# A change to a kernel

A Trainium2 kernel in Tile. Each change is traced through the code before it is run; then its result is given, and at the end why.

## The inputs

From the reference program:

~~~python
D_MODEL = 1024
BATCH = 1
SEQ = 512
DEPTH = 2
GRID_W = 64
CTX_LEN = 256
N_AB_LAYERS = (DEPTH + 1) // 2
N_C_LAYERS = DEPTH // 2
RW_HEADS = 8
RW_HEAD_DIM = 64
RW_DIM = RW_HEADS * RW_HEAD_DIM
DECAY_LORA = 64
ICLR_LORA = 64
GATE_LORA = 128
RW_COLS = 3 * RW_DIM + 2 * DECAY_LORA + 2 * ICLR_LORA + GATE_LORA
RW_SPLITS = (RW_DIM, 2 * RW_DIM, 3 * RW_DIM, 3 * RW_DIM + DECAY_LORA, 3 * RW_DIM + 2 * DECAY_LORA,
             3 * RW_DIM + 2 * DECAY_LORA + ICLR_LORA, 3 * RW_DIM + 2 * DECAY_LORA + 2 * ICLR_LORA)
LN_X_EPS = 64e-5
MLA_HEADS = 8
MLA_NOPE = 64
MLA_ROPE = 32
MLA_V = 64
MLA_QK = MLA_NOPE + MLA_ROPE
MLA_Q_RANK = 384
MLA_KV_RANK = 256
MLA_COLS = MLA_Q_RANK + MLA_KV_RANK + MLA_ROPE
AB_IN = RW_COLS + MLA_COLS
AB_OUT = RW_DIM + MLA_HEADS * MLA_V
GQA_HEADS = 16
GQA_KV_HEADS = 4
GQA_HEAD_DIM = 64
GQA_IN = (GQA_HEADS + 2 * GQA_KV_HEADS) * GQA_HEAD_DIM
N_EXPERTS = 16
N_GROUPS = 4
EXPERTS_PER_GROUP = N_EXPERTS // N_GROUPS
TOP_K = 2
~~~

## The kernel

This version passes the check below. Parts that the changes do not touch are left out, as marked.

~~~python
import numpy as np
from contextlib import ExitStack, nullcontext
import concourse.bass as bass
import concourse.tile as tile
from concourse import mybir
# ... lines 6 to 12 stand in the diff
class Plan:
    ENG={'tensor':'PE','vector':'DVE','scalar':'ACT','gpsimd':'POOL','sync':'SP'}
    class Eng:
        def __init__(self,plan,name): self.plan,self.name,self.real=plan,name,getattr(plan.nc,name)
        def __getattr__(self,m):
            f=getattr(self.real,m)
            if not callable(f): return f
            def call(*a,**k):
                if not self.plan.on: return f(*a,**k)
# ... lines 22 to 42 stand in the diff
        m=np.zeros(1,np.int64)
        for s,n in x.ap[1:]: m=(m[:,None]+s*np.arange(n)[None,:]).ravel() if s else m
# ... lines 45 to 50 stand in the diff
        for n,x in items:
            if not isap(x): continue
            (outs if n in ('0','out','accum_out') else ins).append(x)
        i=len(self.ops); deps=set(); mmul=m in ('matmul','transpose') and eng=='tensor'; dma=m=='dma_start'
        for x,w in [(x,False) for x in ins]+[(x,True) for x in outs]:
            if dma and x.tensor.name.startswith('in_'): continue
            if x.ap[0][0]==0 or (dma and not self.onchip(x)): nm,p0,p1,mk=x.tensor.name,0,1,1
            else: nm,p0,p1,mk=self.area(x)
            if not self.onchip(x): self.dram.add(nm)
            R=self.acc.setdefault(nm,[])
            for (j,q0,q1,mj,wj,pej) in R:
                if (w or wj) and not (w and wj and dma and nm in self.dram) and p0<q1 and q0<p1 and ((mk&mj) or (mmul and w and wj and pej)): deps.add(j)
            R.append((i,p0,p1,mk,w,mmul))
            if nm in self.prev:
                deps.update(self.users.get(self.prev[nm],()))
            self.users.setdefault(nm,set()).add(i)
        deps.discard(i)
        lh=k.get('lhsT'); sh=None
        if mmul:
            l=lh if lh is not None else a[1]; sh=(l.ap[0][1],)
        o=outs[0]; n=1
        for s,c in o.ap[1:]: n*=c
        nin=1
# ... lines 74 to 80 stand in the diff
        @property
        def ins(self): return self
    def onchip(self,x): return x.space!=DRAM
# ... lines 84 to 93 stand in the diff
            if 'scan' in m: return 0.1+n*0.0022
# ... lines 95 to 101 stand in the diff
        for s,c in o['a'][1].ap: b*=c
        row=4*min(self.row(x) for x in o['a'][:2])
        return b/(3.4e5 if row>=2048 else 2.4e5 if row>=1024 else 1e5)
# ... lines 105 to 110 left out
    def stop(self):
        self.on=False; ops=self.ops; N=len(ops)
        G=[]; gi=[0]*N; last=None
        for o in ops:
            key=(o['seg'],o['m'],o['sh'],o['n']) if o['eng']=='tensor' else None
            if key and last and last[0]==key and len(G[last[1]])<32 and not any(d>G[last[1]][0] and gi[d]!=last[1] for d in o['deps']): G[last[1]].append(o['i']); gi[o['i']]=last[1]; continue
            gi[o['i']]=len(G); G.append([o['i']])
# ... lines 118 to 125 stand in the diff
        order=[]; st=[k for k in range(len(G)) if nd[k]==0]; c=nd[:]
        while st:
            k=st.pop(); order.append(k)
# ... lines 129 to 131 left out
        assert len(order)==len(G),'groups wait for each other'
        bl=[0.0]*len(G)
        for k in reversed(order): bl[k]=lat[k]+max((bl[s] for s in succ[k]),default=0.0)
        import heapq
        ready={e:[] for e in self.ENG}; fut=[]; free={e:0.0 for e in self.ENG}; dfree=0.0; c=nd[:]; at=[0.0]*len(G); out=[]
        for k in range(len(G)):
            if c[k]==0: heapq.heappush(ready[eng[k]],(-bl[k],k))
        now=0.0; done=0; wake=[]
        while done<len(G):
            for e in self.ENG:
                while free[e]<=now and ready[e]:
# ... lines 143 to 149 stand in the diff
            if fut: nx.append(fut[0][0])
            while wake and wake[0]<=now: heapq.heappop(wake)
            if wake: nx.append(wake[0])
            if not nx: break
            now=max(now,min(nx))
            while fut and fut[0][0]<=now:
                _,k=heapq.heappop(fut)
                for s in succ[k]:
                    c[s]-=1
                    if c[s]==0: heapq.heappush(ready[eng[s]],(-bl[s],s))
        assert done==len(G)
        self.made=now; self.busy={e:sum(t[k] for k in range(len(G)) if eng[k]==e) for e in self.ENG}
        with self.tc.manual_schedule():
            for k in out:
                for i in G[k]: o=ops[i]; o['f'](*o['a'],**o['k'])
        self.ops=[]
MAGIC=0x5f3759df
def rsqrt(nc,sp,x,n,scale,eps,name,bufs=2,e=None):
    e=e or nc.vector
    v=sp.tile([128,n],F32,name=name+"v",bufs=bufs); y=sp.tile([128,n],F32,name=name+"y",bufs=bufs); t=sp.tile([128,n],F32,name=name+"t",bufs=bufs)
    nc.vector.tensor_scalar(v,x,scale,eps,op0=ALU.mult,op1=ALU.add)
    nc.vector.tensor_scalar(y.bitcast(I32),v.bitcast(I32),1,None,op0=ALU.logical_shift_right)
    nc.vector.tensor_scalar(y.bitcast(I32),y.bitcast(I32),-1,MAGIC,op0=ALU.mult,op1=ALU.add)
    for _ in range(3):
        e.tensor_tensor(t,y,y,ALU.mult)
        if e is nc.gpsimd:
            e.tensor_tensor(t,t,v,ALU.mult); e.tensor_scalar(t,t,-0.5,1.5,op0=ALU.mult,op1=ALU.add); e.tensor_tensor(y,t,y,ALU.mult)
        else:
            e.scalar_tensor_tensor(t,t,-0.5,v,op0=ALU.mult,op1=ALU.mult); e.scalar_tensor_tensor(y,t,1.5,y,op0=ALU.add,op1=ALU.mult)
# ... lines 179 to 187 stand in the diff
    def chm(nm): return both(nm,"chm",2)
    LM=[]; TP=[]; TQ=[]; TR=[]; Lb=[]; Tb=[]; RG={}
    def ring(nm,sh,n):
        R=RG.setdefault(nm,[[],0]); i=R[1]%n; R[1]+=1
        if i==len(R[0]): R[0].append((sa if sp is None else sp).tile(sh,F32,name=f"{nm}{i}"))
        return R[0][i]
    Dend=[None,None]; U_={}; seen=set()
    HS=[slice(0,64),slice(64,128)]
    win=lambda w,d: (w,[1,0,5,4,3,2][w])[d]
    chunk=lambda w,d,ci: (ci if d==0 else 1-ci)
    def addy(ps,ch):
        yv=y[:,:,ch*64:ch*64+64]; pv=ps
        if ch in seen: nc.vector.tensor_tensor(yv,pv,yv,ALU.add)
        else: nc.scalar.copy(yv,pv); seen.add(ch)
    def slots(bk,h,c,hp):
        return bk[HS[h],c,hp,h:h+2].rearrange("p a b -> p (a b)")
    def prep(w,d):
        sp=sa; pre=U_.setdefault(w,[])
        wn=win(w,d); t0=wn*128; V=nc.vector
        rkk=sp.tile([128,3,2,4,64],F32,name="rkk",bufs=1)
        nc.sync.dma_start(rkk,K['rkk'][:,:,wn*2:wn*2+2].rearrange("a p c h t -> p a c h t"))
        r,k,kk=rkk[:,0],rkk[:,1],rkk[:,2]
        T4=lambda nm,tag=None: sp.tile([128,2,4,64],F32,tag=tag or nm,name=nm,bufs=1)
        sgw=sp.tile([128,2,4,65],F32,tag="sg",name="sg",bufs=1); sg=vw(sgw,[[261,2],[65,4],[1,64]]); nc.vector.memset(vw(sgw,[[196,2],[65,4]],64),0.0)
        a=T4("a"); lora=((K['w2'],K['tw1'],K['w0h'],sg,d,big("psw")),(K['a2'],K['a1'],K['a0h'],a,1-d,big("psa")))
        for hp in range(4):
# ... lines 214 to 220 stand in the diff
        edge=lambda t,i: vw(t,[[65,4]],(0,324)[i])
        Dw=sp.tile([128,4],F32,name="Dw",bufs=4); De=sp.tile([128,4],F32,name="De",bufs=4)
        wide=lambda t,o,c=None,p=None: vw(t if p is None else t[p],[[260,2],[65,4],[1,64]] if c is None else [[65,4],[1,64]],o+260*(c or 0))
        nc.scalar.activation(E,Z,AF.Exp,scale=CDEC)
        En=T4("En"); nc.scalar.activation(En,wide(Z,1-d),AF.Exp,scale=-CDEC)
        nc.scalar.activation(Dw,edge(Z,d),AF.Exp,scale=-CDEC); nc.scalar.activation(De,edge(Z,1-d),AF.Exp,scale=CDEC)
        if Dend[d] is not None: V.tensor_tensor(Dw,Dw,Dend[d],ALU.mult)
        Dend[d]=De
        f1=lambda t: t.rearrange("p c h t -> p (c h t)")
        bb=T4("bb"); V.scalar_tensor_tensor(f1(bb),f1(a),1.0,f1(kk),op0=ALU.add,op1=ALU.mult)
        kd=T4("kd","sg")
        for hp in range(4): nc.scalar.activation(kd[:,:,hp,:],a[:,:,hp,:],AF.Identity,scale=K['ka2'][:,hp:hp+1],bias=K['ka1'][:,hp:hp+1])
        V.tensor_tensor(kd,kd,k,ALU.mult)
        ar=ring("AR",[128,2,3,4,64],6); bk=ring("BK",[128,2,4,3,64],2)
        for h,hs in enumerate(HS): V.scalar_tensor_tensor(ar[hs,:,h],kk[hs],-2.0,wide(E,d,None,hs),op0=ALU.mult,op1=ALU.mult)
        V.tensor_tensor(ar[:,:,2],r,wide(E,1-d),ALU.mult)
        V.tensor_tensor(bk[:,:,:,0],bb,En,ALU.mult)
        nc.scalar.copy(bk[:,:,:,2],bk[:,:,:,0])
        V.tensor_tensor(bk[:,:,:,1],kd,En,ALU.mult)
        q=T4("q","bb")
        V.tensor_tensor(q,r,kd,ALU.mult)
        psb=big("psb")
        for hp in range(4):
            nc.tensor.matmul(psb[32*hp:32*hp+32,0,:],lhsT=K['hselrk'][:,hp,:],rhs=q[:,:,hp,:],start=True,stop=True,skip_group_check=True,tile_position=(0,32*hp))
        V.tensor_tensor(bon[:,t0:t0+128],psb[:,0,:],bon[:,t0:t0+128],ALU.add)
        pre.append((wn,ar,bk,Dw))
        yield
# ... lines 248 to 280 left out
    def tload(w,ci,adr):
# ... lines 282 to 285 left out
        nc.vector.tensor_tensor(f(Ts),f(Ts),LM[0][HS[ci]],ALU.mult)
        nc.vector.memset(vw(Ts,[[17,16]]),1.0)
    def tinv(w):
        Ts=U_.pop((w,'T')); tmp=ring("tmp",[128,512],1); M=ring("tm",[128,64],1); V=nc.vector
        for q in (1,2):
            nr=3-q
            tv=vw(tmp,[[4,4],[q,nr],[1,q]])
            V.tensor_tensor(tv,vw(Ts,[[68,4],[16,nr],[0,q]],(q+1)*16+q),vw(Ts,[[68,4],[0,nr],[1,q]],q*16),ALU.mult)
            o=vw(Ts,[[68,4],[16,nr],[1,q]],(q+1)*16); V.tensor_tensor(o,o,tv,ALU.add)
        yield
        for n in (4,8):
            for i in range(8//n):
                o=i*136; t3=vw(tmp,[[n*n,n],[n,n],[1,n]]); m=vw(M,[[n,n],[1,n]])
                V.tensor_tensor(t3,vw(Ts,[[16,n],[0,n],[1,n]],o+16*n),vw(Ts,[[0,n],[1,n],[16,n]],o),ALU.mult)
                V.tensor_reduce(m,t3,mybir.AxisListType.X,ALU.add)
                V.tensor_tensor(t3,vw(Ts,[[16,n],[0,n],[1,n]],o+17*n),vw(M,[[0,n],[1,n],[n,n]]),ALU.mult)
                V.tensor_reduce(vw(Ts,[[16,n],[1,n]],o+16*n),t3,mybir.AxisListType.X,ALU.add)
            yield
        for ci in range(2):
            nc.sync.dma_start(blocks(TR[ci]),Ts[HS[ci]])
            for h,hs in enumerate(HS):
                nc.sync.dma_start(TQ[ci][hs,0:4],half(TR[ci],h,0,4)); nc.sync.dma_start(TP[ci][hs,4:8],half(TR[ci],h,4,4))
        yield
    def tmat(w,ci):
        Ad=U_[w,ci][0]; P,Q=TP[ci],TQ[ci]; f=lambda t: t.rearrange("p a b -> p (a b)")
        Aoff=sp.tile([128,2,4,2,64],F32,name="Aoff",bufs=1); ZZ=Aoff.rearrange("p d a b t -> p (d a b t)").rearrange("p (i d a t) -> p i d a t",i=2,d=2,a=4)
        for d in range(2): nc.vector.tensor_tensor(Aoff[:,d],vw(Ad[:,d],[[64,4],[0,2],[1,64]]),vw(K['moff'][d],[[0,4],[64,2],[1,64]]),ALU.mult)
        nc.vector.transpose(f(P[:,0:4]),f(Q[:,0:4])); nc.vector.transpose(f(Q[:,4:8]),f(P[:,4:8]))
        psG=bigm("psG")
        for d in range(2): mm(psG[:,d],lambda h,hp: Aoff[:,d,hp,h,:],lambda h,hp: Q[:,4*d+hp,:])
        L=Lb[0]
        for h,hs in enumerate(HS): nc.scalar.copy(L[hs,:,:,h],psG[hs])
        z=lambda d,hp: P[:,4*d+hp,:]; T=Tb[ci]; td=P.rearrange("p (d h) t -> p d h t",d=2)
# ... lines 319 to 330 stand in the diff
        nxs=U_.get((w+ci,1-ci,'S')); cs=[chunk(w,d,ci) for d in range(2)]
        if w+ci==0:
            for h,hs in enumerate(HS): nc.vector.memset(su[hs,:,h,0],0.0)
        psX=chm("cX")
        for d in range(2): mm(psX[:,d],lambda h,hp: pre[d][1][:,cs[d],h,hp,:],lambda h,hp: su[:,d,h,0,hp,:])
        X=sp.tile([128,2,4,64],F32,name="X",bufs=1); nc.scalar.copy(X,psX)
        yield
        psU=chm("cU")
        for d in range(2): mm(psU[:,d],lambda h,hp: T[:,d,hp,h,:],lambda h,hp: X[:,d,hp,:])
        for h,hs in enumerate(HS): nc.scalar.copy(su[hs,:,h,1],psU[hs])
        yield
        if nxs is not None:
            psS=chm("cS")
            for d in range(2):
                for hp in range(4):
                    for h,hs in enumerate(HS):
                        nc.tensor.matmul(psS[hs,d,hp,:],lhsT=bkt[:,d,hp,64*h:64*h+64],rhs=su[:,d,h,1,hp,:],start=True,stop=False,skip_group_check=True)
                        nc.tensor.matmul(psS[hs,d,hp,:],lhsT=ident[:,hs],rhs=su[:,d,h,0,hp,:],start=False,stop=True,skip_group_check=True)
            for h,hs in enumerate(HS):
                if ci==0: nc.scalar.copy(nxs[hs,:,h,0],psS[hs])
                else:
                    for d in range(2): nc.vector.tensor_tensor(nxs[hs,d,h,0],psS[hs,d],vw(U_[w+1][d][3][hs],[[1,4],[0,64]]),ALU.mult)
        psY=chm("cY")
        for h,hs in enumerate(HS):
            for i in range(8): d,hp=divmod(i,4); nc.tensor.matmul(psY[hs,d,hp,:],lhsT=su[hs,d,h,0,hp,:],rhs=pre[d][1][hs,cs[d],2,hp,:],start=i==0,stop=False,skip_group_check=True)
            for i in range(8): d,hp=divmod(i,4); hy=nc.tensor.matmul(psY[hs,d,hp,:],lhsT=su[:,d,h,1,hp,:],rhs=rb[:,d,h,hp,:],start=False,stop=True,skip_group_check=True)
# ... lines 357 to 359 left out
    def steps(j):
        w,ci=divmod(j,2)
        u=units(w,ci)
        if ci==0:
            yield next(u); yield next(u)
            yield from prep(w,1)
            yield from u
        elif w+1<W:
            yield next(u); yield next(u)
            yield from prep(w+1,0)
            yield from u
        else: yield from u
    def rwout(w,room):
# ... lines 373 to 377 left out
        sg=sp.tile([128,128],F32,name="sgw",bufs=2); nc.sync.dma_start(sg,K['sgd'][:,s])
        ps=ps_("rm"); nc.tensor.matmul(ps,lhsT=K['bo64'],rhs=yv,start=True,stop=True)
# ... lines 380 to 382 left out
        ps=ps_("rv")
        for q in range(4): nc.tensor.matmul(ps[32*q:32*q+32,0:128],lhsT=K['hs64'],rhs=sq[:,128*q:128*q+128],start=True,stop=True,skip_group_check=True,tile_position=(0,32*q))
        r=rsqrt(nc,sp,ps[:,0:128],128,1.0,64e-5,"ror",2)
        ps=ps_("rr")
# ... lines 387 to 389 left out
        for q in range(4): nc.scalar.activation(d[:,128*q:128*q+128],d[:,128*q:128*q+128],AF.Identity,scale=lnw[:,q:q+1],bias=lnb[:,q:q+1])
        ps=ps_("rb")
# ... lines 392 to 395 left out
        ps=ps_("rg")
        for q in range(4): nc.tensor.matmul(ps[:,128*q:128*q+128],lhsT=g2[:,128*q:128*q+128],rhs=sg,start=True,stop=True)
# ... lines 398 to 401 left out
        return (A[:,0:512],A[:,512:1024],B[:,0:512],B[:,512:1024]),lambda nm: big(nm).rearrange("p a b -> p (a b)"),sp
    def outs(ws,room):
        for w in ws: yield from rwout(w,room)
# ... lines 405 to 415 stand in the diff
        yield from merge(tmat(0,0),steps(2))
        for j in range(N):
            g=[chain(*divmod(j,2))]
            if j+1<N: g.append(then(*([tinv(j//2+1)] if j%2 else []),tmat(*divmod(j+1,2))))
            if j+3<N: g.append(steps(j+3))
            if j in FI: g.append(outs(FI[j],spare))
            yield from merge(*g[::-1])
    def early(ps):
        nonlocal psum
        psum=ps; lm=sa.tile([128,256],F32,name="lm"); LM.append(lm); l3=lm.rearrange("p (a b) -> p a b",a=16)
        nc.gpsimd.memset(lm,1.0); nc.gpsimd.affine_select(l3,l3,[[1,16],[-1,16]],ALU.is_ge,0.0,base=0,channel_multiplier=0)
        TP.append(sa.tile([128,8,64],F32,name="TP0")); nc.gpsimd.memset(TP[0],0.0)
        for i in range(2):
# ... lines 429 to 435 stand in the diff
        for L,nm,n in ((Lb,"L",1),(Tb,"T",2)): L.extend(sp.tile([128,2,4,2,64],F32,name=f"{nm}{len(L)}") for _ in range(n))
        for t in Lb+Tb: nc.gpsimd.memset(t,0.0)
        return thread(),tail
    return early,body
def merge(*gs):
    live=[[g,1.0,0.0] if not isinstance(g,tuple) else [g[0],float(g[1]),0.0] for g in gs]
    while live:
        t=min(live,key=lambda x: x[2])
        SEG[0]+=1
        try: next(t[0]); t[2]+=1.0/t[1]
        except StopIteration: live.remove(t)
        yield
def run_all(g):
    for _ in g: pass
class Lazy(dict):
    def __missing__(self,k):
        self[k]=self.make[k](); return self[k]
def masks():
# ... lines 454 to 462 left out
    out['ident']=np.eye(128,dtype=np.float32)
# ... lines 464 to 500 left out
def consts():
# ... lines 502 to 504 left out
    hs=np.zeros((128,32),np.float32)
# ... lines 506 to 523 left out
    K.ident=K.c['ident']
# ... lines 525 to 531 left out
        ps=pp()
# ... lines 533 to 544 left out
def ada_steps(nc,tc,K,lgs,D,sp,pp,last):
# ... lines 546 to 549 left out
    for i,(l,g,k,h) in enumerate(todo):
# ... lines 551 to 553 left out
        with tc.issue_after(last()) if last() is not None else nullcontext():
            for c in range(4):
                nc.tensor.matmul(ps[32*c:32*c+32,256*h:256*h+256],lhsT=K.sc[:,k,:],rhs=w[:,256*c:256*c+256],start=k+h==0,stop=k==7,skip_group_check=True,tile_position=(0,32*c))
        if i+2<len(todo): q.append(load(*todo[i+2]))
        yield
        if k+h==8:
            nc.vector.tensor_tensor(r,ps,r,ALU.add)
            pt=pp.tile([128,512],F32,tag="psa",name="pta",bufs=1)
            for j in range(4): nc.tensor.transpose(pt[:,128*j:128*j+128],r[:,128*j:128*j+128],K.ident)
            nc.scalar.copy(K.fm[l][:,16*g:16*g+16,:].rearrange("p (q j) c -> p q j c",q=4),
# ... lines 564 to 571 left out
def norm_T(tc,nc,K,A,B,tiles,seg,hi,lo,lf,pp):
    def tr():
        for k in range(8):
            for (c,t0,n) in seg:
                ps=pp()
                for j in range(n): nc.tensor.transpose(ps[:,128*j:128*j+128],tiles[t0+j][:,128*k:128*k+128],K.ident)
                (nc.scalar.copy if n>2 else nc.vector.tensor_copy)(lf[:,k,128*t0:128*(t0+n)],ps[:,:128*n])
    def mod():
        for k in range(8):
            for (c,t0,n) in seg:
                s=slice(128*t0,128*(t0+n))
                nc.scalar.activation(lf[:,k,s],lf[:,k,s],AF.Identity,scale=A()[:,k,c:c+1],bias=B()[:,k,c:c+1])
            split(nc,hi[:,k],lo[:,k],lf[:,k],nc.vector.tensor_copy,nc.vector.tensor_tensor)
            yield k
    return tr,mod
FB=3; LF=8; NQ=2
# ... lines 588 to 593 stand in the diff
        LT=slice(256,768); CX=slice(0,256); FT=(12,13,14,4,5,6,7,0,1,2,3,8,9,10,11)
        def load3(src,v=lambda t: t):
            w=v(sw.tile([128,8,128],F32,name="w",bufs=FB)); nc.sync.dma_start(w,src)
            W=[v(sw.tile([128,8,128],F32R,name="w"+x,bufs=FB)) for x in "hl"]; split(nc,*W,w,nc.scalar.copy,nc.vector.tensor_tensor)
# ... lines 598 to 600 left out
            return [[x[:,k] for x in W] for k0,n in ((0,3),(3,3),(6,2))
                    for W in (load3(D['w_mla'][half,:,k0:k0+n,:],lambda t: t.rearrange("p a b -> p (a b)")[:,:336*n].rearrange("p (k c) -> p k c",c=336)),) for k in range(n)]
        def inproj(W,p1,p2,ks):
            for ps,sl,n in ((p1,LT,512),(p2,CX,256)):
# ... lines 605 to 611 stand in the diff
            xn=[sx.tile([128,1024],F32,name=f"xn{i}") for i in range(6)]
            for i in range(6): nc.sync.dma_start(xn[i],D['xin'][128*i:128*i+128,:])
            xss=sx.tile([128,6],F32,name="xss")
            for i,x in enumerate(xn):
                nc.scalar.activation(xT.rearrange("p a b -> p (a b)")[:,1024*i:1024*i+1024],x,AF.Square,accum_out=xss[:,i:i+1])
            r=rsqrt(nc,sx,xss,6,1.0/1024,EPS,"xr",1)
            for i,x in enumerate(xn):
                if i%2: nc.scalar.activation(x,x,AF.Copy,scale=r[:,i:i+1])
                else: nc.vector.tensor_scalar(x,x,r[:,i:i+1],None,op0=ALU.mult)
            tr,mod=norm_T(tc,nc,K,lambda:A,lambda:B,xn,[(1,2,4),(0,0,2)],hi,lo,xT,pp)
            tr()
            last=ada(tc,nc,K,0,[0],D,ring,pq,sx)
            mkAB(nc,K,K.gp,0,1,8,0)
            A,B=K.AB[0,1]
            with tc.issue_after(last.ins): head=[(ft,load(ft),pp(),pp()) for ft in FT[:3]]
            for k in mod():
                for _,w,p1,p2 in head: inproj(w,p1,p2,(k,))
        with tc.tile_pool(reuse_waits="tile",name="fry",bufs=1) as sy:
            mu1=sy.tile([128,15],F32,name="mu1"); nc.vector.tensor_scalar(mu1,K.p['mu'],-1.0,1.0,op0=ALU.mult,op1=ALU.add)
            kh=sy.tile([128,4],F32,name="kh"); nc.vector.tensor_scalar(kh,K.p['kk'],0.5,None,op0=ALU.mult)
            muh=sy.tile([128,15],F32,name="muh"); nc.vector.tensor_scalar(muh,K.p['mu'],0.5,None,op0=ALU.mult)
            for fi,ft in enumerate(FT):
                if fi<3: _,_,p1,p2=head[fi]
                else:
                    W=load(ft); p1=pp(); p2=pp(); inproj(W,p1,p2,range(8))
                if fi==LF:
                    for t,n in ((w2,'w2'),(a2,'a2')): nc.sync.dma_start(t,D[n])
                pb=sy.tile([128,771],F32,name="pb",bufs=2)
                nc.gpsimd.memset(vw(pb,[[257,2]]),0.0); nc.gpsimd.memset(pb[:,770:771],0.0)
                nc.scalar.copy(pb[:,258:770],p1); nc.scalar.copy(pb[:,1:257],p2[:,:256])
                s=sy.tile([128,769],F32,name="s",bufs=2); nc.gpsimd.tensor_tensor(s,pb[:,0:769],pb[:,2:771],ALU.add)
                m=sy.tile([128,769],F32,name="m",bufs=2)
# ... lines 644 to 646 left out
                if ft>=12:
                    dst,fn=((tw1,AF.Tanh),(a1,AF.Copy),(None,AF.Sigmoid))[ft-12]
                    if dst is not None:
# ... lines 650 to 653 left out
                elif ft>=8:
                    hp=ft-8
                    for a,t0,n in segs: nc.scalar.dma_start(vD[:,hp,t0:t0+n],a)
                    Vs=sy.tile([128,6,2,64],F32,name="Vs",bufs=2)
                    for w0,wn,mo in ((0,2,0),(2,4,257)):
                        ps=pq()
                        for j in range(wn): nc.tensor.transpose(ps[:,128*j:128*j+128],m[:,mo+128*j:mo+128*j+128],K.ident)
                        for c in range(2):
                            for h in range(2):
                                o=Vs[64*h:64*h+64,w0:w0+wn,c,:]
                                i_=ps[64*c:64*c+64].rearrange("p (w x) -> p w x",x=128)[:,0:wn,64*h:64*h+64]
                                (nc.vector.tensor_copy if h else nc.scalar.copy)(o,i_)
                    nc.sync.dma_start(Vd[:,:,hp,:],Vs.rearrange("p w c i -> p (w c) i"))
                else:
                    hp=ft%4; ty=0 if ft<4 else 1
                    for a,t0,n in segs: nc.sync.dma_start(rkk[ty,:,t0//64:(t0+n)//64,hp,:],a.rearrange("p (c t) -> p c t",t=64))
                    if ty==1:
                        kq=K.p['kk'][:,hp:hp+1]
                        sq=sy.tile([128,769],F32,name="sq",bufs=2)
                        nc.scalar.activation(sq,m,AF.Square,scale=kq)
                        rn=sy.tile([128,769],F32,name="rn",bufs=2)
                        for c0,n in ((0,512),(512,257)):
                            ps=pq(); nc.tensor.matmul(ps[:,:n],lhsT=K.c['bones'],rhs=sq[:,c0:c0+n],start=True,stop=True)
                            nc.scalar.activation(rn[:,c0:c0+n],ps[:,:n],AF.Sqrt,bias=K.eps[:,1:2])
                        nc.vector.reciprocal(rn,rn)
                        nc.vector.scalar_tensor_tensor(rn,m,kh[:,hp:hp+1],rn,op0=ALU.mult,op1=ALU.mult)
                        for a,b,t0,n in ((0,256,0,256),(257,769,256,512)):
# ... lines 681 to 686 stand in the diff
                    for i in range(6):
                        ps=pq(); j=0
                        for k in range(8):
                            for a,b in ((hi,0),(hi,1),(lo,0)):
                                nc.tensor.matmul(ps[:,:336],lhsT=a[:,k,128*i:128*i+128],rhs=W[k][b],start=j==0,stop=j==23); j+=1
                        o=sy.tile([128,336],F32,name="pmo",bufs=2); nc.scalar.copy(o,ps[:,:336])
                        jk=sy.tile([128,336],F32,name="pmj",bufs=1)
# ... lines 694 to 700 stand in the diff
            nc.vector.tensor_tensor(K.ms[:,:,0:2],K.rq,K.rq,ALU.mult)
        pw.__exit__(None,None,None)
KB=3
MIXK=(4,5,6,0,1,2,3,7)
def rope_tables():
    half=8; out={}
    pos=np.arange(512); rc=np.stack([pos//64,pos%64])
    for nm,d in (('m',32),('g',64)):
        hh=d//4
        inv=(np.float32(10000.0)**(-np.arange(hh,dtype=np.float32)/np.float32(hh))).astype(np.float32)
# ... lines 711 to 717 left out
def pack_mid(I):
    f=np.float32; A=lambda x: np.ascontiguousarray(x,dtype=f); o={}
# ... lines 720 to 729 left out
def attention(nc,K,sp,psc,ppt,ppv,qt,prep,keys,v,nh,jobs,oT):
# ... lines 731 to 739 left out
            nm=sp.tile([128,1],F32,name="nm",bufs=8); i1=nc.vector.tensor_reduce(nm,ps[:,:n],X,ALU.max,negate=True)
# ... lines 741 to 746 left out
    def values(h,q0,nq,nk,PR):
# ... lines 748 to 755 left out
        T=turn(0); yield
        for kt in range(nk):
            N=turn(kt+1) if kt<nk-1 else None
# ... lines 759 to 769 left out
    def first(i,out):
# ... lines 771 to 785 left out
def mla(tc,nc,K,D,pm,oT,tail,mid):
    with tc.tile_pool(reuse_waits="tile",name="ml",bufs=1,side="right") as sp:
# ... lines 788 to 792 left out
        with tc.tile_pool(reuse_waits="tile",name="mlu",bufs=1) as su, tc.tile_pool(reuse_waits="tile",name="ro2",bufs=1,side="right") as sr, tc.tile_pool(reuse_waits="tile",name="mlp",bufs=1,space=PSUM) as pp_:
            pp=lambda nm,n: pp_.tile([128,512],F32,name=nm,bufs=n)
# ... lines 795 to 797 left out
            W={}
# ... lines 799 to 805 left out
            CS={}
            for nm,o in (('q',0),('k',128)):
                cg=su.tile([128,4,32],F32,name="cg"+nm); nc.gpsimd.tensor_tensor(cg,rp[:,:,0:32],vw(mg,[[0,4],[1,32]],o+64),ALU.mult)
                sg=su.tile([128,4,32],F32,name="sg"+nm); nc.gpsimd.tensor_tensor(sg,rp[:,:,32:64],vw(mg,[[0,4],[1,32]],o+96),ALU.mult)
# ... lines 810 to 813 left out
            def tile_(i):
                lat=i>=2; p=ps_[i]
# ... lines 816 to 847 left out
                for nm,x,o,n,dst in (('q',qf,64,8,qf),('k',p,640,1,kr)):
                    cg,sg,gr=CS[nm]; st=96 if n==8 else 0; xr=x[:,:,64:96] if n==8 else pr; dr=xr if n==8 else kr
# ... lines 850 to 867 left out
        with tc.tile_pool(reuse_waits="tile",name="mla",bufs=1) as sa, tc.tile_pool(reuse_waits="tile",name="msc",bufs=2,space=PSUM) as psc, tc.tile_pool(reuse_waits="tile",name="mpt",bufs=2,space=PSUM) as ppt, tc.tile_pool(reuse_waits="tile",name="mpv",bufs=2,space=PSUM) as ppv:
# ... lines 869 to 878 left out
            def prep(h,q0,nq,j):
                if (h,j)==(2,0): go(K.late)
                qh,ql=[sa.tile([96,256],F32R,name="q"+x,bufs=3) for x in "hl"]; kh,kl=kd[h]
                turned(qt,0,h,q0,nq,qh,ql,slice(0,128*nq)); yield
                def passes(qi):
                    s=slice(128*(qi-q0),128*(qi-q0)+128)
                    return [(qh[:,s],kh),(qh[:,s],kl),(ql[:,s],kh)]
                return passes
# ... lines 887 to 890 left out
def outload(nc,D,wname,sw):
    def load(u):
        P=[]
        for k2 in range(4):
            w=sw.tile([128,2,512],F32,name="w",bufs=2); nc.sync.dma_start(w,D[wname][u,:,2*k2:2*k2+2])
            P.append([sw.tile([128,2,512],F32R,name="w"+y,bufs=4) for y in "hl"]); split(nc,*P[-1],w,nc.scalar.copy,nc.vector.tensor_tensor)
# ... lines 897 to 925 left out
    for T in (6,4):
# ... lines 927 to 947 left out
def moe_rows(nc,K,D,l,make,cs):
    g=make("n"); nc.scalar.dma_start(g,bass.AP(tensor=D['n2row'].tensor,offset=D['n2row'].offset+1024*l,ap=[[0,128],[1,1024]]))
    R={}
    for c in cs:
        R[c]=[]
        for n,v in (("A",4),("B",3),("G",5)):
            t=make(f"{n}{c}"); rowb(nc,K,t.rearrange("p (a b) -> p a b",a=2),l,v,c); R[c].append(t)
        nc.vector.scalar_tensor_tensor(R[c][0],R[c][0],1.0,g,op0=ALU.add,op1=ALU.mult)
    return R
def moe_norm(nc,K,D,l,xs,streams,AB,h2d,sc,sp,pq):
    T=len(xs); st={}
    def first():
        rw=sp.tile([128,8,16],F32,name="rw"); nc.scalar.dma_start(rw,D['rw']); A,B=K.AB[l,2]
        ps=pq("prk",1); id4=K.ident; cs=sorted(AB); n=len(cs)
# ... lines 962 to 994 left out
def raw(nc,pool,src,tag="w",n=6):
    R=[]
# ... lines 997 to 1000 left out
def moe(tc,nc,K,D,l,xs,streams,AB,sc,wr,shared,S,N,h2d,Yd,wtab,side,free,pp,done,ahead):
    T=len(xs); NF=NE+S; NB=NF+MAXO
    with ExitStack() as st:
        pool=lambda nm,**k: st.enter_context(tc.tile_pool(reuse_waits="tile",name=nm+str(l),bufs=1,**k))
        sp,sw,sx=[pool(n,side=side) for n in ("mo","mw","mx")]
# ... lines 1006 to 1014 left out
        def load(R,n=0,first=False):
            P=[]
            for j,w in enumerate(R): P.append([sw.tile([128,1024],F32R,name="w"+y,bufs=8) for y in "hl"]); split(nc,*P[-1],w,nc.scalar.copy,(nc.gpsimd if (j<n if first else j>=6-n) else nc.vector).tensor_tensor)
            return P
        def mm(ps,a,b,first,last):
            for n,(x,y) in enumerate(((a[0],b[0]),(a[0],b[1]),(a[1],b[0]))): nc.tensor.matmul(ps,lhsT=x,rhs=y,start=first and n==0,stop=last and n==2)
# ... lines 1021 to 1031 left out
        def ffn(xT,P,emit,mid=lambda: None,hold=()):
# ... lines 1033 to 1050 left out
        def chain(items,plain,begin=lambda: None,at=None,hold=()):
# ... lines 1052 to 1054 left out
            for j,(_,ready) in enumerate(items):
                P,emit,end=ready(); now=xT
# ... lines 1057 to 1065 left out
        with tc.tile_pool(reuse_waits="tile",name=f"mr{l}",bufs=1) as sr:
            R=lambda nm,*sh: sr.tile([128,*sh],F32,name=nm)
# ... lines 1068 to 1095 left out
            hsel=V.tensor_tensor(sel[:,0:T],EE[:,0],EE[:,1],ALU.add)
# ... lines 1097 to 1109 left out
            io=C['io'][:,0:16]; nb=R("nb",16); nc_=sr.tile([128,16,T-1],F32,tag="gt",name="nc"); V.tensor_tensor(nc_,vw(cnt,[[1,16],[0,T-1]]),vw(C['nth'],[[0,16],[1,T-1]]),ALU.is_gt)
            V.tensor_reduce(nb,nc_,X,ALU.add)
            on=R("on",16); V.memset(on,1.0); pos=io; base=io; nl=nb; thr=None
            if S:
                hv=R("hv",16); V.memset(hv,0.0); V.tensor_scalar(hv[:,NS:16],cnt[:,NS:16],128.0,None,op0=ALU.is_gt)
                ch=R("ch",16); V.tensor_tensor_scan(ch,on,hv,0.0,ALU.mult,ALU.add)
                pos=R("pos",16); V.scalar_tensor_tensor(pos,ch,2.0,io,op0=ALU.mult,op1=ALU.subtract)
                V.tensor_scalar(pos,pos,ch[:,15:16],15.0,op0=ALU.subtract,op1=ALU.add); V.tensor_tensor(pos,pos,hv,ALU.mult)
                V.tensor_tensor(ch,io,ch,ALU.subtract); V.tensor_tensor(pos,pos,ch,ALU.add)
                base=R("base",16); V.tensor_scalar(base,pos,float(16-S),0.0,op0=ALU.subtract,op1=ALU.max); V.tensor_tensor(base,base,pos,ALU.add)
                V.scalar_tensor_tensor(hv,pos,float(16-S),hv,op0=ALU.is_ge,op1=ALU.mult)
                nl=R("nl",16); V.tensor_tensor(nl,nb,hv,ALU.subtract)
                thr=R("thr",16); V.tensor_scalar(thr,hv,128.0,128.0,op0=ALU.mult,op1=ALU.add)
            end=R("end",16); V.tensor_tensor_scan(end,on,nl,0.0,ALU.mult,ALU.add)
# ... lines 1124 to 1162 left out
        def share(i,end=lambda: None):
# ... lines 1164 to 1203 left out
                        s=slice(512*u,512*u+512); po=pp("py",2); nc.tensor.matmul(po,lhsT=oh,rhs=y[:,s],start=True,stop=True)
# ... lines 1205 to 1213 left out
        def put_on(j):
            nonlocal W,P
            with tc.issue_after(seen[HP].ins) if j<2 else nullcontext(),tc.issue_after(K.evac.ins) if j<2 else nullcontext(): P=load(W,PP if j==0 else PL if j==1 else P0 if S else P1,j==0)
            W=fetch(j+1)
# ... lines 1218 to 1226 left out
        W=wr[3] if len(wr)>2 else fetch(0)
# ... lines 1228 to 1234 left out
        def first():
# ... lines 1236 to 1252 left out
def gpart(nc,D,wr,u):
    R=[]
    for k2 in range(4):
        R.append(wr.tile([128,2,512],F32,tag="w",name="wg",bufs=6)); nc.sync.dma_start(R[-1],D['w_g'][u,:,2*k2:2*k2+2])
    return R
def gqa(tc,nc,K,D,xs,rn,wr,W2,oT,room,mid):
    X=mybir.AxisListType.X
    with tc.tile_pool(reuse_waits="tile",name="gq",bufs=1) as sp:
        qt=sp.tile([128,4,16,64],F32,name="qt"); kt_=sp.tile([128,6,4,64],F32,name="kt"); vv=sp.tile([128,6,4,64],F32,name="vv")
        with tc.tile_pool(reuse_waits="tile",name="gu",bufs=1) as su, tc.tile_pool(reuse_waits="tile",name="gp",bufs=5,space=PSUM) as pp_:
# ... lines 1263 to 1266 left out
            CS={}
            for nm,o in (('q',0),('k',128)):
                cg=su.tile([128,4,64],F32,name="cg"+nm); nc.gpsimd.tensor_tensor(cg,rp[:,:,0:64],vw(gg,[[0,4],[1,64]],o),ALU.mult)
                sg=su.tile([128,4,64],F32,name="sg"+nm); nc.gpsimd.tensor_tensor(sg,rp[:,:,64:128],vw(gg,[[0,4],[1,64]],o+64),ALU.mult)
                CS[nm]=(cg,sg)
            def load(R,n=4):
                P=[]
                for j,w in enumerate(R):
                    P.append([su.tile([128,2,512],F32R,name="w"+y,bufs=5) for y in "hl"]); split(nc,*P[-1],w,nc.scalar.copy,(nc.vector if j<n else nc.gpsimd).tensor_tensor)
                return P
            def project(u,i,P):
                lat=i>=2; ps=pp_.tile([128,512],F32,name="ps"); j=0
# ... lines 1279 to 1300 left out
            P=[]
# ... lines 1302 to 1331 left out
            for u in (0,1):
                P=load(gpart(nc,D,wr,u))
                if u:
                    R=room(); pt=lambda: pp_.tile([128,512],F32,name="pt",bufs=3)
# ... lines 1336 to 1338 left out
        with tc.tile_pool(reuse_waits="tile",name="gat",bufs=1) as sa, tc.tile_pool(reuse_waits="tile",name="gsc",bufs=2,space=PSUM) as psc, tc.tile_pool(reuse_waits="tile",name="gpt",bufs=2,space=PSUM) as ppt, tc.tile_pool(reuse_waits="tile",name="gpv",bufs=2,space=PSUM) as ppv:
# ... lines 1340 to 1342 left out
            def prep(h,q0,nq,j):
                if h not in qd: yield from queries_of(h,[sa.tile([128,512],F32R,name=f"qs{y}",bufs=2) for y in range(2)],pt)
                if (h,j)==(2,0):
                    with tc.issue_after(K.late[0].ins),tc.issue_after(K.late[1].ins): mid()
                ka,kb=kv[h//4]; q=qd[h]
                return lambda qi: [(q[:,128*(qi-2):128*(qi-2)+128],ka),(q[:,128*(qi-2):128*(qi-2)+128],kb)]
# ... lines 1349 to 1351 left out
    I={k:np.asarray(v) for k,v in I.items()}
# ... lines 1353 to 1355 left out
def program(tc,D,out):
    nc=Plan(tc,tc.nc)
    with tc.tile_pool(reuse_waits="tile",name="g",bufs=1) as gp, tc.tile_pool(reuse_waits="tile",name="dr",bufs=1,space=DRAM) as dp:
# ... lines 1359 to 1366 left out
        def pool(nm,side='left',**k):
            p=tc.tile_pool(reuse_waits="tile",name=nm,bufs=1,side=side,**k); return p,p.__enter__()
        close=lambda p: p.__exit__(None,None,None)
        py,gy=pool("gy"); y=gy.tile([128,4,768],F32,tag="y",name="y")
        p4,g4=pool("g4"); tw1=g4.tile([128,768],F32,name="tw1"); a1=g4.tile([128,768],F32,name="a1"); w2=g4.tile([128,512],F32,name="w2"); a2=g4.tile([128,512],F32,name="a2")
        c=K.c; RW=[]; pd,dp2=pool("rwd",space=DRAM); dp2=nc.pool(dp2)
        def early(psum):
            po,gro=pool("ro","right")
            bon=gro.tile([128,768],F32,name="bon"); nc.gpsimd.memset(bon,0.0)
            ro=gro.tile([128,1024],F32,name="roc"); nc.sync.dma_start(ro[:,0:512],D['sel2']); nc.sync.dma_start(ro[:,512:1024],D['g2'])
            bo=gro.tile([128,160],F32,name="bo64")
            for o,n,m in ((0,'bones',128),(128,'hsel',32)): nc.vector.tensor_scalar(bo[:,o:o+m],c[n],1.0/64,None,op0=ALU.mult)
            pa,sa=pool("rwa","right"); sa=nc.pool(sa)
            ph=sa.tile([128,24],F32,name="ph")
            for o,n,cc,x,z in ((0,'w0',8,0.5,0.0),(8,'a0',8,0.5,0.0),(16,'ka',4,0.5,0.0),(20,'ka',4,-0.5,1.0)):
                nc.vector.tensor_scalar(ph[:,o:o+cc],K.p[n],x,z,op0=ALU.mult,op1=ALU.add)
            hs=sa.tile([128,4,32],F32,name="hs"); nc.vector.tensor_tensor(hs,vw(K.c['hsel'],[[0,4],[1,32]]),vw(K.p['rk'],[[1,4],[0,32]]),ALU.mult)
            Q=dict(dp=dp2,rkk=rkk,Vd=Vd,tw1=tw1,a1=a1,w2=w2,a2=a2,w0h=ph[:,0:8].rearrange("p (d h)->p d h",d=2),a0h=ph[:,8:16].rearrange("p (d h)->p d h",d=2),
                ka2=ph[:,16:20],ka1=ph[:,20:24],hselrk=hs,ident=K.ident,smask=c['smask'],moff=[c['moff0'],c['moff1']],mstr=[c['mstr0'],c['mstr1']],minc=[c['minc0'],c['minc1']],
                vD=vD,sgd=sgd,lnw=K.p['lnw'],lnb=K.p['lnb'],sel2=ro[:,0:512],g2=ro[:,512:1024],bo64=bo[:,0:128],hs64=bo[:,128:160])
            first,body=rwkv(tc,nc,Q,y,bon,sa); RW.extend((po,pa,Q,body)); return first(psum)
        front(tc,nc,K,D,rkk,vD,pm,Vd,sgd,(tw1,a1,w2,a2),early); po,pa,Q,body=RW
        with tc.tile_pool(reuse_waits="tile",name="rwp",bufs=1) as sp, tc.tile_pool(reuse_waits="tile",name="rwps",bufs=1,space=PSUM) as pp:
            sp,pp=nc.pool(sp),nc.pool(pp); main,tail=body(sp,pp); nc.start()
# ... lines 1391 to 1395 left out
        W=[]
# ... lines 1397 to 1410 left out
        with tc.tile_pool(reuse_waits="tile",name="op",bufs=1) as sp:
# ... lines 1412 to 1433 left out
        p5,pw,oT,load,W=o1
        pr,gr=pool("wr1"); pr2,gr2=pool("mq1"); pt1,tg=pool("gt1"); ga=gates(nc,K,1,[1],tg); mo=moe_rows(nc,K,D,1,lambda n: gx.tile([128,1024],F32,tag={"n":"x0","A1":"mG0","B1":"x1","G1":"mG1"}[n],name="l"+n),(1,)); sc=gr.tile([128,4,4,4],F32,name="sc1")
        pn,nm=pool("nm1"); np1,npp1=pool("nmp1",space=PSUM); pq=lambda n,b: npp1.tile([128,512],F32,name=n,bufs=b)
        with tc.tile_pool(reuse_waits="tile",name="og",bufs=1) as sp:
# ... lines 1438 to 1454 left out
~~~

## The check

Each version is built for the chip and then run in the instruction-level simulator with its race detector on. The run must end, and the outputs must be finite and agree with the reference within bounds. A version can fail by a data race, a semaphore race, a deadlock, NaN or inf, wrong values, a read of memory that it has not written, or a refusal by the build. The simulator fills memory that was never written with NaN and refuses most reads of bytes that still belong to an earlier tile. Tile gives a tile its slot at its first write; tiles of one tag take their slots in the order in which the code first writes them, while other ready work may be reordered; a deadlock over slots is found when the kernel is built.

## Change 1, to the kernel above

~~~diff
--- before.py
+++ after.py
@@ -6,7 +6,7 @@
 F32=mybir.dt.float32; F32R=mybir.dt.float32r; I32=mybir.dt.int32
 AF=mybir.ActivationFunctionType; ALU=mybir.AluOpType
 PSUM=bass.MemoryType.PSUM; DRAM=bass.MemoryType.DRAM; SEG=[0]
-UE=3000; FI={9:(0,1),10:(3,)}; TL=((2,),(4,5))
+FI={9:(0,1),10:(3,4)}; TL=((2,),(5,))
 CDEC=float(np.exp(np.float64(-0.5)))
 def vw(ap, dims, off=0):
     return bass.AP(tensor=ap.tensor, offset=ap.offset+off, ap=[list(ap.ap[0])]+[list(d) for d in dims])
@@ -22,21 +22,20 @@
                 return self.plan.keep(self.name,m,f,a,k)
             return call
     class Pool:
-        def __init__(self,plan,pool): self.plan,self.pool=plan,pool
+        def __init__(self,plan,pool,bufs): self.plan,self.pool,self.bufs=plan,pool,bufs
         def tile(self,shape,dt,**k):
             t=self.pool.tile(shape,dt,**k)
-            if self.plan.on:
-                key=(id(self),k.get('tag') or k['name']); R=self.plan.slots.setdefault(key,[]); R.append(Plan.tid(t)); n=k.get('bufs',1)
-                if len(R)>n: self.plan.prev[R[-1]]=R[-1-n]
+            key=(id(self),k.get('tag') or k['name']); R=self.plan.slots.setdefault(key,[]); R.append(Plan.tid(t)); n=k.get('bufs',self.bufs)
+            if len(R)>n: self.plan.prev[R[-1]]=R[-1-n]
             return t
     def __init__(self,tc,nc):
-        self.tc,self.nc,self.on=tc,nc,False
+        self.tc,self.nc,self.on,self.slots,self.prev=tc,nc,False,{},{}
         for n in self.ENG: setattr(self,n,Plan.Eng(self,n))
     def __getattr__(self,n): return getattr(self.nc,n)
     @staticmethod
     def tid(x): return x.tensor.name
-    def pool(self,p): return Plan.Pool(self,p)
-    def start(self): self.on=True; self.ops=[]; self.slots={}; self.prev={}; self.acc={}; self.users={}; self.dram=set()
+    def pool(self,p,bufs=1): return Plan.Pool(self,p,bufs)
+    def start(self): self.on=True; self.ops=[]; self.acc={}; self.users={}; self.dram=set()
     @staticmethod
     def area(x):
         ps,pn=x.ap[0]; ps=max(ps,1); p0=x.offset//ps; f0=x.offset%ps
@@ -45,6 +44,7 @@
         m=np.unique(m)+f0; lo=int(m.min()); b=np.zeros(int(m.max())-lo+1,np.uint8); b[m-lo]=1
         return x.tensor.name,p0,p0+pn,int.from_bytes(np.packbits(b,bitorder='little').tobytes(),'little')<<lo
     def keep(self,eng,m,f,a,k):
+        x_r=lambda x: x.dtype==F32R
         isap=lambda x: hasattr(x,'tensor') and hasattr(x,'ap')
         outs=[]; ins=[]
         items=[(str(i),x) for i,x in enumerate(a)]+list(k.items())
@@ -74,7 +74,7 @@
         if ins:
             for s,c in ins[0].ap[1:]: nin*=c
         op=dict(i=i,eng=eng,m=m,f=f,a=a,k=k,deps=deps,seg=SEG[0],n=n,nin=nin,p=o.ap[0][1],sh=sh,out=o.tensor.name,psum=any(self.inpsum(x) for x in ins+outs))
-        op['t']=self.cost(op); self.ops.append(op)
+        op['r']=mmul and x_r(lh if lh is not None else a[1]); op['t']=self.cost(op); self.ops.append(op)
         return Plan.Later(op)
     class Later:
         def __init__(self,op): self.op=op
@@ -84,10 +84,11 @@
     def inpsum(self,x): return x.space==PSUM
     def cost(self,o):
         e,n,m=o['eng'],o['n'],o['m']
-        if m=='dma_start': return 0.06 if e=='sync' else 1.0
+        if m=='dma_start': return 0.06 if e=='sync' else 0.53
         if e=='tensor':
             if m=='transpose': return 0.109 if n>=128 else 0.07
             k=o['sh'][0]; c=0.072 if n<=64 else n*0.00168
+            if o['r']: return max(0.03,n*0.000444)
             if o['p']==32: return c*0.4
             return c*(0.34 if k==64 and n>64 else 1.0)
         if e=='vector':
@@ -95,7 +96,7 @@
             if m=='tensor_reduce': return 0.08+o['nin']*0.0012
             if m in ('tensor_scalar','tensor_copy','memset') and not o['psum']: return 0.08+n*0.0007
             return 0.1+n*0.00115
-        if e=='scalar': return 0.22+n*0.00076
+        if e=='scalar': return (0.3 if o['psum'] or m=='copy' else 0.38)+n*0.00055 if n>16 else 0.2
         return 0.9+n*0.002
     def wire(self,o):
         b=4
@@ -118,8 +119,8 @@
             if key: last=(key,len(G)-1)
         deps=[set(gi[d] for i in g for d in ops[i]['deps'])-{k} for k,g in enumerate(G)]
         eng=[ops[g[0]]['eng'] for g in G]; dma=[ops[g[0]]['m']=='dma_start' for g in G]
-        t=[sum(ops[i]['t'] for i in g) for g in G]; SEM=0.07
-        lat=[(2.2+self.wire(ops[g[0]])) if dma[k] else t[k]+(0.1 if eng[k]=='tensor' else 0)+SEM for k,g in enumerate(G)]
+        t=[sum(ops[i]['t'] for i in g) for g in G]; SEM=0.07; LAT=dict(sync=2.4,gpsimd=3.0)
+        lat=[(LAT[eng[k]]+self.wire(ops[g[0]])) if dma[k] else t[k]+(0.1 if eng[k]=='tensor' else 0)+SEM for k,g in enumerate(G)]
         succ=[[] for _ in G]; nd=[len(d) for d in deps]
         for k,d in enumerate(deps):
             for x in d: succ[x].append(k)
@@ -143,7 +144,7 @@
                     _,k=heapq.heappop(ready[e]); done+=1; out.append(k); at[k]=now
                     free[e]=now+t[k]; heapq.heappush(wake,free[e])
                     if dma[k]:
-                        b=self.wire(ops[G[k][0]]); dfree=max(dfree,now)+b; end=dfree+2.2
+                        b=self.wire(ops[G[k][0]]); dfree=max(dfree,now)+b; end=dfree+LAT[eng[k]]
                     else: end=now+lat[k]
                     heapq.heappush(fut,(end,k))
             nx=[]
@@ -179,9 +180,9 @@
     return y
 def rwkv(tc, nc, K, y, bon, sa):
     ident=K['ident']; W=6; NS=4; sp=pp=None; psum=None; last=[None]
-    def mm(ps,l,r):
+    def mm(ps,l,r,first=True):
         for hp in range(4):
-            for h,hs in enumerate(HS): last[0]=nc.tensor.matmul(ps[hs,hp,:],lhsT=l(h,hp),rhs=r(h,hp),start=True,stop=True,skip_group_check=True).ins
+            for h,hs in enumerate(HS): last[0]=nc.tensor.matmul(ps[hs,hp,:],lhsT=l(h,hp),rhs=r(h,hp),start=first,stop=True,skip_group_check=True).ins
     def big(nm): return psum(nm) if pp is None else pp.tile([128,4,128],F32,tag="big",name=nm,bufs=4)
     def both(nm,tag,n): return pp.tile([128,2,4,64],F32,tag=tag,name=nm,bufs=n)
     def bigm(nm): return both(nm,"bigm",1)
@@ -214,7 +215,7 @@
             for wt,x,_,_,g,ps in lora: nc.tensor.matmul(ps[:,hp,:],lhsT=wt[64*g:64*g+64,hp*128:(hp+1)*128],rhs=x[64*g:64*g+64,t0:t0+128],start=True,stop=True)
         for _,_,bias,o,_,ps in lora:
             for hp in range(4): nc.scalar.activation(o[:,:,hp,:],ps[:,hp,:].rearrange("p (c t) -> p c t",c=2),AF.Tanh,scale=0.5,bias=bias[:,d,hp:hp+1])
-        V.tensor_scalar(sg,sg,0.5,0.5,op0=ALU.mult,op1=ALU.add)
+        nc.scalar.activation(sg,sg,AF.Copy,scale=0.5,bias=0.5)
         Z=sp.tile([128,2,4,65],F32,name="Z0",bufs=1); E=sp.tile([128,2,4,65],F32,name="E0",bufs=1)
         for v,op in (((-1,259),ALU.subtract if d else ALU.add),((1,260),ALU.add if d else ALU.subtract)):
             V.tensor_tensor_scan(vw(Z,[[v[0],260]],v[1]),K['smask'],vw(sgw,[[v[0],260]],v[1]),0.0,ALU.mult,op)
@@ -319,12 +320,13 @@
         yield
         for i in range(3):
             psX=bigm("psX")
-            for d in range(2): mm(psX[:,d],lambda h,hp: L[:,d,hp,h,:],lambda h,hp: z(d,hp))
+            if i==2: nc.tensor.matmul(psX.rearrange("p d a t -> p (d a t)"),lhsT=ident,rhs=f(P),start=True,stop=False,skip_group_check=True)
+            for d in range(2): mm(psX[:,d],lambda h,hp: L[:,d,hp,h,:],lambda h,hp: z(d,hp),i<2)
             if i<2:
                 Z=ZZ[:,i]; nc.vector.tensor_tensor(Z,psX,td,ALU.add); z=lambda d,hp,Z=Z: Z[:,d,hp,:]
                 yield
             else:
-                for h,hs in enumerate(HS): nc.vector.tensor_tensor(T[hs,:,:,h],psX[hs],td[hs],ALU.add)
+                for h,hs in enumerate(HS): nc.scalar.copy(T[hs,:,:,h],psX[hs])
         yield
     def chain(w,ci):
         _,rb,bkt=U_.pop((w,ci)); su=U_.pop((w,ci,'S')); T=Tb[ci]; pre=U_[w]
@@ -405,11 +407,6 @@
     def tail(room): return merge(*[outs(ws,room) for ws in TL])
     def then(*gs):
         for g in gs: yield from g
-    def urgent(g,n):
-        while True:
-            with tc.high_priority(offset=n): x=next(g,g)
-            if x is g: return
-            yield
     def thread():
         N=2*W
         vload(0,0); vload(0,1)
@@ -429,7 +426,7 @@
             TR.append(K['dp'].tile([64,16,129],F32,name=f"tdr{i}"))
             for h,hs in enumerate(HS): nc.sync.dma_start(half(TR[i],h,0,8),TP[0][hs])
         TQ.append(sa.tile([128,8,64],F32,name="TQ0")); TP.append(sa.tile([128,8,64],F32,name="TP1")); TQ.append(sa.tile([128,8,64],F32,name="TQ1"))
-        yield from urgent(then(prep(0,0),steps(0),steps(1),tinv(0)),UE)
+        yield from then(prep(0,0),steps(0),steps(1),tinv(0))
     def body(s,p):
         nonlocal sp,pp
         sp,pp=s,p
@@ -588,6 +585,7 @@
 def front(tc,nc,K,D,rkk,vD,pm,Vd,sgd,lora,early):
     tw1,a1,w2,a2=lora
     with tc.tile_pool(reuse_waits="tile",name="fr",bufs=1) as sp, tc.tile_pool(reuse_waits="tile",name="frp",bufs=8-NQ,space=PSUM) as pp_, tc.tile_pool(reuse_waits="tile",name="frq",bufs=NQ,space=PSUM) as pq_:
+        pp_,pq_=nc.pool(pp_,8-NQ),nc.pool(pq_,NQ)
         pp=lambda: pp_.tile([128,512],F32,name="ps")
         pq=lambda: pq_.tile([128,512],F32,name="psq")
         hi=sp.tile([128,8,768],F32R,name="hhi"); lo=sp.tile([128,8,768],F32R,name="hlo")
@@ -605,7 +603,7 @@
                 for k in ks:
                     for j,(a,b) in enumerate(((W[0],hi),(W[0],lo),(W[1],hi))):
                         nc.tensor.matmul(ps[:,:n],lhsT=a[:,k,:],rhs=b[:,k,sl],start=k+j==0,stop=k==7 and j==2)
-        pw=tc.tile_pool(reuse_waits="tile",name="frw",bufs=1); sw=pw.__enter__()
+        pw=tc.tile_pool(reuse_waits="tile",name="frw",bufs=1); sw=nc.pool(pw.__enter__())
         with tc.tile_pool(reuse_waits="tile",name="frx",bufs=1) as sx:
             ring=lambda sh,nm: sx.tile(sh,F32,tag="adaw",name=nm,bufs=5)
             xT=sx.tile([128,8,768],F32,name="xT")
@@ -681,6 +679,7 @@
                             nc.sync.dma_start(rkk[2,:,t0//64:(t0+n)//64,hp,:],rn[:,a:b].rearrange("p (c t) -> p c t",t=64))
         WL=wlat(0)
         with tc.tile_pool(reuse_waits="tile",name="frz",bufs=1) as sy:
+            sy=nc.pool(sy)
             def latent():
                 for half in range(2):
                     W=WL if half==0 else wlat(1)
@@ -694,7 +693,7 @@
                         for a,b,c in (((0,336,0),) if half==0 else ((0,48,1),(48,304,2),(304,336,3))): nc.scalar.activation(jk[:,a:b],o[:,a:b],AF.Square,accum_out=K.ms[:,i,c:c+1])
                         nc.sync.dma_start(pm[128*i:128*i+128,336*half:336*half+336],o)
                         yield
-            run_all(merge(latent(),early(lambda nm: pp().rearrange("p (a b) -> p a b",a=4))))
+            nc.start(); run_all(merge(latent(),early(lambda nm: pp().rearrange("p (a b) -> p a b",a=4)))); nc.stop()
             t=sy.tile([128,6,2],F32,name="mst"); nc.vector.tensor_tensor(t[:,:,0],K.ms[:,:,0],K.ms[:,:,1],ALU.add); nc.vector.tensor_scalar(t[:,:,1],K.ms[:,:,2],1.5,None,op0=ALU.mult)
             r=rsqrt(nc,sy,t.rearrange("p i c -> p (i c)"),12,1.0/384,EPS,"rqa",1)
             nc.vector.tensor_copy(K.rq.rearrange("p i c -> p (i c)"),r)
~~~

### Trace

1. The diff, in order.
 - `UE` goes; `FI` and `TL` move window 4 from the tail to trip 10.
 - `Plan.Pool` gets `bufs` and always fills `slots`/`prev`, which `__init__` now creates and `start()` no longer clears.
 - `keep` stores `op['r']`; `cost`, `lat` and the DMA end time get new constants (`LAT`).
 - `mm` gets `first`.
 - In `prep`, `sg` moves from VectorE to ScalarE.
 - In `tmat` trip i=2, P is added by an identity matmul into `psX`; T is a ScalarE copy.
 - `urgent` goes.
 - In `front`, `pp_`, `pq_`, `sw`, `sy` are wrapped; `latent` and `early` run between `nc.start()` and `nc.stop()`.

2. Windows. `win` gives for w=0..5 the pairs (0,1),(1,0),(2,5),(3,4),(4,3),(5,2). Window 4 gets its d=0 share at w=4 and its d=1 share at w=3; window 3 likewise at 3 and 4. Step w=4 is trips j=8 and 9. `yield from merge(*g[::-1])` finishes trip 9 before trip 10 is recorded, so `outs((3,4))` reads y after both shares. Windows 0 and 1 end at j=3. Windows 2 and 5 end at j=11 and are left to the tail. `FI` and `TL` together name 0,1,3,4,2,5, each once. Two windows in sequence in one trip is what j=9 does with the same `spare`; the tail still merges two generators, each now one window long. Closed.

3. `Pool`. `k.get('tag') or k['name']` is now evaluated with the plan off too. The printed calls on wrapped pools (`ps`, `psq`, `w`, `"w"+x`, `pmo`, `pmj`, `mst`, and rsqrt's names) all carry a name. Defaults: `nc.pool(pp_,8-NQ)` is 6 and `nc.pool(pq_,NQ)` is 2, equal to the Tile pools' `bufs`. The others default to 1 with Tile `bufs=1`. Counts agree.

4. Does `prev` from before `start()` mislead? `users` is cleared in `start()`, so a predecessor whose uses were all emitted earlier adds no edge, and its uses precede in emitted order anyway. The important case is `WL=wlat(0)`, loaded with the plan off but read by recorded matmuls. It makes three `w`, three `wh` and three `wl` tiles with FB=3. `wlat(1)` makes three more; `prev` of each is the WL tile three back. Half 0's 6 trips of 24 matmuls are recorded as users before `wlat(1)` is called, so the new splits wait for them. Without the retained slots this edge would be missing; with them it is present. A wrapper whose `id` is reused only prepends old names; `R[-1-n]` still counts from the end. Closed.

5. Can reordering exceed the slots? Each tile's accesses depend on the recorded users of the tile n back, so at most one tile per residue modulo n is live. For psq, n=2: trip 2's group waits for trip 0's ScalarE copy and so on to half 1's trip 5. For pmj, n=1: each new tile waits for the former's Square users. `sgw` and `kd` share tag `sg`; the scans on `sgw` are recorded before `kd` is made. `bb` is read by `bk[:,:,:,0]` before `q` is made. No cycle.

6. Can groups form a cycle? A group appends only to the last tensor group and refuses a dependency recorded after its first member in another group. A dependency recorded earlier lies in a closed group. Acyclic.

7. DRAM hazard: `keep` drops write-after-write when both are DMAs to DRAM. `early` zero-fills `TR[i]` by `dma_start(half(TR[i],h,0,8),TP[0][hs])`, and `tinv(0)`, now in the same recording, writes `blocks(TR[ci])`. Could the plan put the zero-fill after the blocks, wiping them? No edge forbids it. Timing decides. The zero-fill needs only the memset of `TP[0]` on gpsimd, modelled at 0.9+512*0.002 = 1.9 µs, behind a few other memsets. It has no other printed predecessor. The block write needs the rkk load (2.4 µs), prep, the intermediate steps, tload's result and the whole `tinv` multiply/reduce chain, a long serial path of DMAs and VectorE work. The sync queue costs 0.06 µs per DMA, so a ready zero-fill does not sit until then. It also feeds the reading DMA into TQ, so its `bl` is not the lowest. The list scheduler emits it first, and Tile then tracks the write-after-write in emitted order. The readers `TQ[ci][hs,0:4]` and `TP[ci][hs,4:8]` depend on both writes because `w or wj` holds and one is a read. The overwrite of `TP[0]` follows the zero-fill's read. Closed by these times rather than by an edge.

8. `pm` is written by recorded DMAs to disjoint slices and read later. The stores into rkk and the w2/a2 loads precede `start()`; Tile orders those. `K.ms` is read after `stop()`.

9. `cost` reads `o['r']`, set just before it on the same line. `LAT[eng[k]]` has only sync and gpsimd; a DMA recorded on scalar would raise a KeyError. Of the printed scalar DMAs, `nc.scalar.dma_start(vD...)` is in the FT loop before `start()`, and those in `moe_rows` and `moe_norm` run outside the recorded stretches. Latent, `load3`, prep, tinv, early and `rwout` print `nc.sync`. Lines 248–280 and 1391–1395 are left out, so this is closed only for printed lines. `Later.ins` keeps `last[0]=...ins` working.

10. `sg`: Copy with immediate scale and bias. The Trainium skill's ScalarE page gives `func(scale*in+bias)` with immediates allowed, so 0.5*tanh+0.5 is unchanged. The view covers 0..258 and 261..519 in the pattern [261,2],[65,4],[1,64]; the memset pads at 64,129,194,259 and 260,325,390,455 are untouched. The in-place write has the same pattern as the read. Closed.

11. `tmat` i=2. `psX` is [128,2,4,64], 512 fp32, one bank. The identity matmul has lhsT [128,128], rhs `f(P)` [128,512], output [128,512]: legal sizes. Flattened index (d,hp,t) equals P's 4*d+hp,t, which is what `td` views. It has `start=True`, and the next sixteen have `start=False`. The PSUM page of the Trainium skill says `first_mm` clears the bank's bits on the written quadrants and a write sets them; here all four quadrants and 512 columns are written, so the sixteen 64-column products add, each once. Trips 0 and 1 pass `i<2` true, as before. In the plan the sixteen overlap the identity's area, so they depend on it. They have n=64 against 512, so they form a separate later group on the PE. The copies read after all. `T[hs,:,:,h]` and `psX[hs]` are both [64,2,4,64]. P is not rewritten before; its later writers carry WAR edges. Closed.

12. Removing `urgent` removes only priorities, and the recorded order replaces them. Inputs such as `D['sel2']` reach `keep`, which already skips names starting with `in_`.

13. Weighing. No printed fault remains. The riskiest new access is the TR zero-fill against the block write, closed by step 7: the fill is ready after one short memset chain, the blocks only after prep and tinv. Residual risk is a scalar DMA or a helper in the unseen lines. The forecast is that the version passes.

Verdict before the run: it passes the check (chance of passing: 77 in 100).

### Result

The version passed the check.

## Why change 1 passed

A near version deadlocked:

~~~text
DeadlockException: Deadlock detected!
Tile wh_1597 (needed by I-1695, InstTensorCopy from kernel.py::164) is waiting for a slot of tag 'wh' (without tag= or offset=, a tile's tag is its name) of pool 'frw' (bufs=3); all of that tag's slots are held by wh_1495, wh_1501, wh_1507.
Tile psq_1560 (needed by I-1733, InstMatmult from kernel.py::164) is waiting for a slot of tag 'psq' (without tag= or offset=, a tile's tag is its name) of pool 'frq' (bufs=2); all of that tag's slots are held by psq_1525, psq_1551.
If the tiles on a line above must be live at the same time, raise bufs= for their tag or give some of them another tag.
[cut]
~~~

From that version to this one:

~~~diff
--- before.py
+++ after.py
@@ -26,10 +26,9 @@
         def tile(self,shape,dt,**k):
             t=self.pool.tile(shape,dt,**k)
-            if self.plan.on:
-                key=(id(self),k.get('tag') or k['name']); R=self.plan.slots.setdefault(key,[]); R.append(Plan.tid(t)); n=k.get('bufs',self.bufs)
-                if len(R)>n: self.plan.prev[R[-1]]=R[-1-n]
+            key=(id(self),k.get('tag') or k['name']); R=self.plan.slots.setdefault(key,[]); R.append(Plan.tid(t)); n=k.get('bufs',self.bufs)
+            if len(R)>n: self.plan.prev[R[-1]]=R[-1-n]
             return t
     def __init__(self,tc,nc):
-        self.tc,self.nc,self.on=tc,nc,False
+        self.tc,self.nc,self.on,self.slots,self.prev=tc,nc,False,{},{}
         for n in self.ENG: setattr(self,n,Plan.Eng(self,n))
     def __getattr__(self,n): return getattr(self.nc,n)
@@ -37,5 +36,5 @@
     def tid(x): return x.tensor.name
     def pool(self,p,bufs=1): return Plan.Pool(self,p,bufs)
-    def start(self): self.on=True; self.ops=[]; self.slots={}; self.prev={}; self.acc={}; self.users={}; self.dram=set()
+    def start(self): self.on=True; self.ops=[]; self.acc={}; self.users={}; self.dram=set()
     @staticmethod
     def area(x):
@@ -46,4 +45,5 @@
         return x.tensor.name,p0,p0+pn,int.from_bytes(np.packbits(b,bitorder='little').tobytes(),'little')<<lo
     def keep(self,eng,m,f,a,k):
+        x_r=lambda x: x.dtype==F32R
         isap=lambda x: hasattr(x,'tensor') and hasattr(x,'ap')
         outs=[]; ins=[]
@@ -75,5 +75,5 @@
             for s,c in ins[0].ap[1:]: nin*=c
         op=dict(i=i,eng=eng,m=m,f=f,a=a,k=k,deps=deps,seg=SEG[0],n=n,nin=nin,p=o.ap[0][1],sh=sh,out=o.tensor.name,psum=any(self.inpsum(x) for x in ins+outs))
-        op['t']=self.cost(op); self.ops.append(op)
+        op['r']=mmul and x_r(lh if lh is not None else a[1]); op['t']=self.cost(op); self.ops.append(op)
         return Plan.Later(op)
     class Later:
@@ -89,4 +89,5 @@
             if m=='transpose': return 0.109 if n>=128 else 0.07
             k=o['sh'][0]; c=0.072 if n<=64 else n*0.00168
+            if o['r']: return max(0.03,n*0.000444)
             if o['p']==32: return c*0.4
             return c*(0.34 if k==64 and n>64 else 1.0)
~~~

The easiest break lies where the recorded stretch meets tiles made before it. `WL=wlat(0)` takes its `w`, `wh` and `wl` tiles from `sw` before `nc.start()`, with FB=3, but the matmuls that read them are recorded. `wlat(1)` then takes three more of each tag. The plan orders a new tile behind the old tile's users only through `self.plan.prev[R[-1]]=R[-1-n]`, so the older name must be in `R`.

In the near version `R` was filled only under `if self.plan.on:`, and `start()` emptied it again. The `wlat(1)` tiles then found no predecessor, so no edge held their splits behind half 0's matmuls. The message fits: `wh_1597` waits while `wh_1495`, `wh_1501` and `wh_1507` hold all three slots, and `psq_1560` waits behind `psq_1525` and `psq_1551`. Likely the plan emitted a half 1 split before half 0's last readers; the message does not print the whole cycle.

Here every `tile()` call on a wrapped pool is listed and `slots` and `prev` outlive `start()`, so `deps.update(self.users.get(self.prev[nm],()))` supplies the edge. The rule comes from the code and the message. The `op['r']` cost also differs and can alter the plan's order, but adds no dependency.

On a chip. No chip run of this version is shown, and a pass in the simulator leaves that open.

The trace in hindsight. The forecast was right. Step 4 decided it: it names the edge missing "without the retained slots", and the near version's deadlock bears that out. Step 5 holds too: `early` takes its PSUM tiles from `pp`, so only `latent` feeds the `psq` chain, and uses emitted before `start()` are covered by emitted order, as step 4 says. Step 7 rested on modelled times and on the left-out `half`, `blocks` and `tload`; the pass settles that order for this build only. Step 9 left unseen scalar DMAs open; the build settles that none raised a KeyError. Step 11's accumulation is settled in the simulator only.

To carry over. When a planner that reorders instructions starts recording midway, check that tiles allocated before the start still appear in its slot history if their readers are recorded, so that later tiles of the tag wait for those readers.
